# A change to a kernel

A Trainium2 kernel in raw Bass. Each change is traced through the code before it is run; then its result is given, and at the end why.

## The inputs

From the reference program:

~~~python
D_MODEL = 1024
BATCH = 1
SEQ = 1024
DEPTH = 1
DEC_BATCH = 8
DEC_SEQ = 1
PAST_LEN = 1024
PAGE_SIZE = 128
N_META = 16
D_RWKV = D_MODEL // 2
RWKV_HEAD = 64
H_RWKV = D_RWKV // RWKV_HEAD
LORA_DECAY = 64
LORA_A = 64
LORA_GATE = 128
D_FOX = D_MODEL // 2
FOX_HEAD = 64
H_FOX = D_FOX // FOX_HEAD
D_FF = 4 * D_MODEL
Q_BLOCK = 128
D_SHIFT = 3 * D_RWKV + LORA_DECAY + LORA_A + LORA_GATE
D_FOX_IN = 3 * D_FOX + H_FOX
D_GATES = 2 * D_MODEL
D_IN = D_SHIFT + D_FOX_IN + D_GATES
RMS_EPS = 1e-6
GN_EPS = 64e-5
kernel_name = 'rwkv7_fox_gated_hybrid_step'
~~~

The reference program's inputs, by name, type and shape:

~~~text
x_prompt: float32 [1, 1024, 1024]
x_sample: float32 [8, 1, 1024]
state_shift: float32 [1, 8, 1792]
state_wkv: float32 [1, 8, 8, 64, 64]
cache_k: float32 [1, 80, 128, 8, 64]
cache_v: float32 [1, 80, 128, 8, 64]
cache_logf: float32 [1, 80, 128, 8]
page_table: int32 [8, 8]
meta_tokens: float32 [16, 1024]
norm_mix: float32 [1, 1024]
w_in: float32 [1, 1024, 5384]
mu_shift: float32 [1, 1792]
w0: float32 [1, 512]
w_decay_up: float32 [1, 64, 512]
a0: float32 [1, 512]
w_a_up: float32 [1, 64, 512]
w_g_up: float32 [1, 128, 512]
k_k: float32 [1, 512]
k_a: float32 [1, 512]
r_k: float32 [1, 8, 64]
ln_x_w: float32 [1, 512]
ln_x_b: float32 [1, 512]
b_forget: float32 [1, 8]
w_br_rwkv: float32 [1, 512, 1024]
w_br_fox: float32 [1, 512, 1024]
w_out: float32 [1, 1024, 1024]
norm_ffn: float32 [1, 1024]
w_ffn_up: float32 [1, 1024, 4096]
w_ffn_down: float32 [1, 4096, 1024]
norm_final: float32 [1024]
~~~

## The kernel

This version passes the check below. Parts that the changes do not touch are left out, as marked.

~~~python
from contextlib import ExitStack
import numpy as np
import concourse.bass as bass
from concourse import mybir
from concourse.alu_op_type import AluOpType as ALU
F32 = mybir.dt.float32
F32R = mybir.dt.float32r
I32 = mybir.dt.int32
ACT = mybir.ActivationFunctionType
AX = mybir.AxisListType
P = 128
D = 1024
KT = D // P
T_META, SEQ, DEC = 16, 1024, 8
TP = T_META + SEQ
TS = TP + DEC
TT = 1050
NG, G = 3, TT // 3
# ... lines 19 to 22 left out
HP = NH // 2
# ... lines 24 to 38 left out
PV_RW, PV_FOX, PV_GATE, PV_BR, PV_OUT, PV_FF = 7, 6, 8, 8, 4, 32
V_FOX0 = PV_RW
V_GATE0 = V_FOX0 + PV_FOX
V_BR0 = V_GATE0 + PV_GATE
V_OUT0 = V_BR0 + PV_BR
V_FF0 = V_OUT0 + PV_OUT
PAIRS = V_FF0 + PV_FF
N_UP = PV_FF // 2
V_DN0 = V_FF0 + N_UP
PV_FILL = PV_FOX + PV_GATE
# ... lines 49 to 51 left out
SB_COLS = 56904
class Order:
    def __init__(self, eng, sem):
        self.eng, self.sem, self.base, self.n = eng, sem, 0, 0
# ... lines 56 to 58 left out
        self.eng.wait_ge(self.sem, self.base + self.n)
    def enter(self, i, per, first=0):
        self.outer, self.per = self.base + self.n, per
        self.base, self.n = i * per + (self.outer - first * per), 0
    def leave(self, count):
# ... lines 64 to 78 stand in the diff
        def sem(name):
            return ctx.enter_context(nc.semaphore(name))
        ctx.enter_context(nc.sbuf_tensor("sb", [P, SB_COLS], F32))
        sb_at = nc.sbuf_base - 4 * SB_COLS
# ... lines 83 to 86 left out
        gate_dram = nc.dram_tensor("gate_dram", [2 * KT, P, TT], F32, kind="Internal").ap()
# ... lines 88 to 91 left out
        def own(name, at, *dims, dtype=F32):
            assert at + int(np.prod(dims)) <= SB_COLS
            return nc.alloc_sbuf_tensor_at(name, [P, *dims], dtype, offset=sb_at + 4 * at).ap()
        placed = 0
        def keep_tensor(name, *dims):
# ... lines 97 to 101 left out
        W = keep_tensor("weights", 2, D)
# ... lines 103 to 107 left out
        par = keep_tensor("params", V_ALL)
        lfT = keep_tensor("log_forget", TT)
        ht_at = placed
        HT = keep_tensor("normed", KT, TT)
        FX = keep_tensor("fox", 12, TT)
# ... lines 113 to 115 left out
        def view(at, *dims):
            n = int(np.prod(dims))
            assert ar <= at and at + n <= SB_COLS, (at, n)
            v = arena[:, at - ar:at - ar + n]
            if len(dims) == 2:
                v = v.rearrange("p (a b) -> p a b", a=dims[0])
            if len(dims) == 3:
                v = v.rearrange("p (a b c) -> p a b c", a=dims[0], b=dims[1])
            if len(dims) == 4:
                v = v.rearrange("p (a b c d) -> p a b c d", a=dims[0], b=dims[1], c=dims[2])
            return v
        class Region:
            def __init__(self, at, n):
                self.at, self.end = at, at + n
# ... lines 130 to 137 left out
        XT = view(ar, KT, TT)
# ... lines 139 to 142 left out
        ar_end = SB_COLS - HP * TT - 8 * HP * DEC
# ... lines 144 to 153 left out
        w_in = [sem("w_in0"), sem("w_in1")]
        unit_done = sem("unit_done")
        evac = [sem("evac0"), sem("evac1")]
        act_order, dve_order = sem("act_order"), sem("dve_order")
        out_stored, kv_stored, sh_stored = sem("out_stored"), sem("kv_stored"), sem("sh_stored")
        sp_stored = sem("sp_stored")
        sq_ready, sq_added = sem("sq_ready"), sem("sq_added")
# ... lines 161 to 177 stand in the diff
        end_done, end_added, end_squared = sem("end_done"), sem("end_added"), sem("end_squared")
        norms = []
        for n in range(2):
            norms.append((own(f"squares{n}", ar + KT * TT, 2, TT), view(ar + (KT + 2) * TT, TT),
                          view(rw_end + KT * TT if n == 0 else ar + (KT + 3) * TT, TT)))
        norms.append((norms[1][0], norms[1][1], view(ar + (KT + 4) * TT, TT)))
# ... lines 184 to 188 left out
        wb_at = ar + -(-(KT + 5) * TT // 8) * 8
        WSB = [[own(f"wb_split{s}{h}", wb_at + (2 * s + h) * D if s + h < 2 else wl_at, D, dtype=F32R)
                for h in range(2)] for s in range(2)]
        yf_high = own("yf_high", ht_at, 2, HP, TT, dtype=F32R)
        YS = yf_high[:, 0], own("y_low", SB_COLS - HP * TT, HP, TT, dtype=F32R)
        FOXS = yf_high[:, 1], own("f_low", ht_at + KT * TT, HP, TT, dtype=F32R)
        MGS = (own("mg_high", wb_at + 3 * D, KT, TT, dtype=F32R),
               own("mg_low", ht_at + (KT + HP) * TT, KT, TT, dtype=F32R))
# ... lines 197 to 203 stand in the diff
            TSUM[name] = [[both[:, x, k] for k in range(KH)] for x in range(2)]
        end_a, end_b = own("tail_a", ht_at + 4 * KT * G, 4, G, dtype=F32R), \
            own("tail_b", SB_COLS - HP * TT - 760, 12, G, dtype=F32R)
        tails = [end_a[:, i] for i in range(4)] + [end_b[:, i] for i in range(12)]
# ... lines 208 to 223 stand in the diff
        fs_b = own("ff_tiles_b", wb_at + 3 * D, KT, TT, dtype=F32R)
        fs_c = own("ff_tiles_c", SB_COLS - HP * TT, HP, TT, dtype=F32R)
        at0 = [0, 1, 2, 3, 4, 5, 6, 7, 8, 9, 12, 13, 14, 15, 16, 17]
# ... lines 227 to 232 stand in the diff
        def tile_of(x, k):
# ... lines 234 to 240 stand in the diff
                pe.wait_ge(evac[s], v - filled if filled else v)
            for k in range(nk):
                if ready is not None:
                    ready(k)
                for wh, xh in ((0, 0), (0, 1), (1, 0)):
                    for g in range(NG):
                        n = min(G, TS - g * G)
# ... lines 248 to 253 stand in the diff
            if not isinstance(v, int) or v > 0:
                act.wait_ge(unit_done, 2 * v + s - 1)
            act.copy(of[0][s][0], W[:, s]).then_inc(w_hi[s], 1)
        def dve_split(dve, v, s, of=BRO):
            dve.wait_ge(w_hi[s], v + (of[1] + 1))
            dve.tensor_tensor(of[0][s][1], W[:, s], of[0][s][0], ALU.subtract).then_inc(w_split[s], 1)
# ... lines 260 to 276 left out
        def act_rms(act, n):
# ... lines 278 to 283 left out
            act.activation(rstd, rstd, ACT.Exp, scale=-0.5).then_inc(rms_ready[n], 1)
        def dve_add_square(dve, n, k, slot):
# ... lines 286 to 289 left out
            dve.tensor_tensor(sqsum, sqsum, sq[:, slot], ALU.add).then_inc(sq_added, 1)
# ... lines 291 to 295 left out
        def normed0(dve, k):
            h = HT[:, k, :] if isinstance(k, int) else HT[:, bass.ds(k, 1), :].rearrange("p o n -> p (o n)")
            gain = par[:, V_NM + k:V_NM + k + 1] if isinstance(k, int) else par[:, bass.ds(k + V_NM, 1)]
            dve.scalar_tensor_tensor(h, h, gain, norms[0][2], ALU.mult, ALU.mult).then_inc(h_ready, 1)
        class Filler:
            def __init__(self, pe, v, ns=0, first=None):
                self.pe, self.v, self.ns, self.first = pe, v, ns, first
                late = [*range(NS, KT), *range(NS)] if ns or first else list(range(KT))
                self.left = [(s, g, i, k) for s in range(2) for g in range(NG)
                             for i, k in enumerate(late[::-1] if ns and (NG * s + g) % 2 else late)]
            def run(self, n=None):
                for s, g, i, k in self.left[:n]:
                    m = NG * s + g
                    at = slice(g * G, (g + 1) * G)
                    if i == 0:
                        if g == 0 and self.ns:
                            self.pe.wait_ge(wf_done[s], self.v - V_FOX0)
                        elif g == 0:
                            self.pe.wait_ge(w_in[s], 16 * self.v + 16)
                        self.pe.wait_ge(sub_read, 2 * NG * self.v + (m + 1 - 2 * NG * V_FOX0))
                    if m == 0 and self.first is not None and k < NS:
                        self.pe.wait_ge(self.first, k + 1)
# ... lines 318 to 325 left out
                    if i == KT - 1:
                        last.then_inc(unit_done if g == NG - 1 else sub_done, 1)
# ... lines 328 to 546 left out
        MG = FX[:, HP:3 * HP, :]
# ... lines 548 to 555 left out
        def _(sp):
# ... lines 557 to 607 left out
            def load_lf(n):
                dst = lfp[:, :, n] if isinstance(n, int) else lfp[:, :, bass.ds(n, 1)].rearrange("p g o h -> p (g o) h")
# ... lines 610 to 621 left out
            def keep_kv(c, s):
                t = 2 * (c - C_FOX) + s
                dst, src = (A["o_kv"][:, t, :], FX[:, HP + t, :]) if isinstance(c, int) else \
# ... lines 625 to 643 left out
            def sp_gate(x, s):
                sp.wait_ge(sub_read, 2 * NG * x + (2 * NG * PV_FOX + NG * s + NG + 2))
                dst = gate_dram[2 * x + s] if isinstance(x, int) else gate_dram[bass.ds(2 * x + s, 1)]\
# ... lines 647 to 742 left out
            def gates_back(n):
                for s in range(2):
                    src = gate_dram[2 * n + s] if isinstance(n, int) else gate_dram[bass.ds(2 * n + s, 1)]\
                        .rearrange("o p n -> (o p) n")
                    sp.dma_start(GR[:, s], src).then_inc(g_back[s], 16)
            def reload(v, s):
                sp.wait_ge(w_split[s], v + (PV_RW - V_BR0))
# ... lines 750 to 774 left out
            def store_a(n):
                sp.wait_ge(fu_act.sem, fu_act.after(n, "sqa"))
                sp.dma_start(ff_dram[2 * n], RA[n % 2][:, 0:TS]).then_inc(ra_st[n % 2], 16)
            def store_b(n):
                sp.wait_ge(fu_act.sem, fu_act.after(n, "sqb"))
                sp.dma_start(ff_dram[2 * n + 1], RB[n % 2][:, 0:TS]).then_inc(rb_st[n % 2], 16)
            def load_ff(c, k):
                n = (KT * c + k) // 2
# ... lines 783 to 792 stand in the diff
                if n < N_UP - 1:
                    store_a(n)
            for k in range(KT):
                sp.wait_ge(fu_pe.sem, fu_pe.after(N_UP - 1, FS_FREE[k]))
# ... lines 797 to 800 left out
            for c in range(FF_CH):
                for j in range(KT // 2):
# ... lines 803 to 806 left out
                    if c + 1 < FF_CH:
                        if j == 0 and c == 0:
                            sp.wait_ge(fu_dve.sem, fu_dve.after(N_UP - 1, "gb"))
                            sp.wait_ge(fu_pe.sem, fu_pe.after(N_UP - 1, "gb"))
                        if j == 0 and c:
                            sp.wait_ge(unit_done, 2 * (V_DN0 + KT // 2 * c))
# ... lines 813 to 823 left out
        def _(pe):
            def first_tile(k, s):
                if k == 0:
                    pe.wait_ge(w_split[s], 1)
# ... lines 828 to 832 left out
                if k == KT - 1:
                    last.then_inc(unit_done, 1)
# ... lines 835 to 846 left out
            def key_sums(n0):
                def ready(k):
# ... lines 849 to 861 left out
            pe.wait_ge(evac[0], PV_RW)
# ... lines 863 to 1255 left out
            pe_unit_split(pe, V_BR0, 0, YS, lambda k: pe.wait_ge(y_split, k + 1), of=BRO, nk=HP)
            pe.wait_ge(da_step, 11)
            pe_unit_split(pe, V_BR0, 1, FOXS, lambda k: pe.wait_ge(f_split, k + 1), of=BRO, nk=HP)
            with pe.Fori(V_BR0 + 1, V_OUT0) as v:
                pe_unit_split(pe, v, 0, YS, of=BRO, nk=HP)
# ... lines 1261 to 1269 stand in the diff
            def s_wait(n, name):
                pe.wait_ge(us_lo, len(S_ORDER) * n + S_ORDER.index(name) + 1)
            def product(n, name, weights, bank, more=False):
                for k in range(KH):
# ... lines 1274 to 1280 left out
            def tail_group(n, name, weights, bank):
                for k in range(KT):
                    if n == 0:
                        t_wait("g2", k)
                    for wh, xh in ((0, 0), (0, 1), (1, 0)):
                        last = pe.matmul(PS[:, bank, 0:TS - 2 * G], weights[wh][:, k * P:(k + 1) * P],
                                         TEND[xh][k][:, 0:TS - 2 * G], start=(k == 0 and wh + xh == 0),
                                         stop=(k == KT - 1 and wh == 1))
                fu_pe.done(last, name)
            def half(ws, x):
                return [w[:, x * KH * P:(x + 1) * KH * P] for w in ws]
            for n in range(N_UP):
                pe.wait_ge(w_split[0], V_FF0 + n + (PV_RW - V_BR0 + 1))
                if n:
                    pe.wait_ge(fu_dve.sem, fu_dve.after(n - 1, "ga"))
                else:
                    pe.wait_ge(evac[0], V_FF0 - PV_FILL)
                tail_group(n, "ga", WUP[0], 0)
                s_wait(n, "s5")
                if n:
# ... lines 1301 to 1306 stand in the diff
                    pe.wait_ge(fu_dve.sem, fu_dve.after(n - 1, "c11"))
                product(n, "p1", SSUM["s1"], 2)
                pe.wait_ge(fu_act.sem, fu_act.after(n, "e5"))
# ... lines 1310 to 1320 stand in the diff
                product(n, "p7", SSUM["s7"], 2, more=True)
                s_wait(n, "s2")
                pe.wait_ge(fu_act.sem, fu_act.after(n, "e4"))
                product(n, "p2", SSUM["s2"], 3, more=True)
                s_wait(n, "s6")
                if n:
                    pe.wait_ge(fu_dve.sem, fu_dve.after(n - 1, "c22"))
# ... lines 1328 to 1334 stand in the diff
                pe_unit_split(pe, v0, 0, x, lambda k: pe.wait_ge(ff_ready, KT * c + (k + 1)))
                pe_unit_split(pe, v0, 1, x)
                with pe.Fori(1, KT // 2 - (c == FF_CH - 1)) as j:
                    pe_unit_split(pe, j + v0, 0, x)
                    pe_unit_split(pe, j + v0, 1, x)
# ... lines 1340 to 1358 left out
            pe.wait_ge(w_split[1], PAIRS - PV_FILL)
            pe.wait_ge(evac[1], PAIRS - 1 - PV_FILL)
            pe_end(0, 0, KT)
            pe_end(1, 0, KT)
            pe.wait_ge(evac[0], PAIRS - PV_FILL)
# ... lines 1364 to 1369 left out
        def _(act):
# ... lines 1371 to 1374 left out
            for k in range(KT):
                act.wait_ge(tile_in[k], 16)
                act.activation(H0[0][:, k], HT[:, k, :], ACT.Identity,
                               scale=par[:, V_NM + k:V_NM + k + 1]).then_inc(h0_hi, 1)
# ... lines 1379 to 1395 left out
            for p in range(HP):
                act.activation(YT[:, p, :], YT[:, p, :], ACT.Exp, scale=-0.5).then_inc(kinv_made, 1)
# ... lines 1398 to 1401 left out
            act.copy(g3(f_part), grp(0)).then_inc(f_kept, 1)
# ... lines 1403 to 1442 left out
            def act_chunk(c, gates, early=True):
# ... lines 1444 to 1502 left out
                for p in range(HP):
                    ch_act.done(act.activation(YTc[:, p], PS[:, 0, p * C:(p + 1) * C], ACT.Identity,
                                               scale=par[:, V_LW + p:V_LW + p + 1],
# ... lines 1506 to 1549 left out
            for p in range(HP):
                act.activation(YD[:, p, 0:DEC], PS[:, 3, p * DEC:(p + 1) * DEC], ACT.Identity,
                               scale=par[:, V_LW + p:V_LW + p + 1],
                               bias=par[:, V_LB + p:V_LB + p + 1]).then_inc(ds_act, 1)
            gate_pair(PV_GATE - 1, range(NG, 2 * NG), more=False)
            def v_out(ts):
                for t in ts:
                    act.wait_ge(vt_ready, t + 1)
                    act.copy(vnat[0:C, t, :], PS[0:C, 4 + t % 2, :]).then_inc(vt_read, 1)
# ... lines 1559 to 1598 left out
            for k in range(HP):
                act.copy(YS[0][:, k], YT[:, k, :]).then_inc(yh_made, 1)
            act_split(act, V_BR0, 1, of=BRO)
            act.wait_ge(da_step, 11)
            for k in range(HP):
                act.copy(FOXS[0][:, k], FX[:, k, :]).then_inc(fh_made, 1)
# ... lines 1605 to 1614 left out
            def t_high(name, k):
                i = T_ORDER.index((name, k))
                nf = lambda t: par[:, V_NF + t:V_NF + t + 1]
                if name == "g2":
                    dst, src, scale = TEND[0][k][:, 0:TS - 2 * G], XT[:, k, 2 * G:TS], nf(k)
                elif name == "t5":
                    dst, src, scale = TSUM[name][0][k], XT[:, KH + k, G:2 * G], nf(KH + k)
                elif name == "t2":
                    dst, src, scale = TSUM[name][0][k], XT[:, k, 0:G], nf(k)
                elif name in ("t1", "t4", "t3"):
                    r = 3 * k + ("t1", "t4", "t3").index(name)
# ... lines 1626 to 1635 stand in the diff
                    act_split(act, j + (V_OUT0 + 1), s, of=BRO)
                if k >= KH:
                    if k > KH:
# ... lines 1639 to 1666 stand in the diff
            def square_b(n):
                act.wait_ge(fu_dve.sem, fu_dve.after(n, "gb"))
                fu_act.done(act.activation(RB[n % 2][:, 0:TS], RB[n % 2][:, 0:TS], ACT.Square), "sqb")
            def ff_high(c, k):
# ... lines 1671 to 1680 stand in the diff
                    a2_high(n)
                    square_b(n - 1)
# ... lines 1683 to 1720 stand in the diff
                    for k in range(KT // 2):
                        ff_high(0, k)
                act.wait_ge(fu_dve.sem, fu_dve.after(n, "ra"))
                fu_act.done(act.activation(RA[n % 2][:, 0:TS], RA[n % 2][:, 0:TS], ACT.Square), "sqa")
                if more:
                    s_high(n + 1, "s6")
# ... lines 1727 to 1735 left out
            for b in range(2):
                act.wait_ge(ra_st[b], 16 * (N_UP // 2))
                act.wait_ge(rb_st[b], 16 * (N_UP // 2))
            for j in range(KT // 2):
                for s in range(2):
# ... lines 1741 to 1743 left out
                    act.wait_ge(evac[s], v + 1 - PV_FILL)
# ... lines 1745 to 1756 left out
            def end_exp(g, count):
                act.wait_ge(rms_ready[2], count)
                part = rstd[:, g * G:(g + 1) * G]
                act.activation(part, part, ACT.Exp, scale=-0.5).then_inc(rms_ready[2], 1)
# ... lines 1761 to 1770 left out
        def _(dve):
# ... lines 1772 to 1775 left out
            for k in range(KT):
                dve.wait_ge(tile_in[k], 16)
                dve.wait_ge(h0_hi, k + 1)
                dve.scalar_tensor_tensor(H0[1][:, k], HT[:, k, :], par[:, V_NM + k:V_NM + k + 1],
                                         H0[0][:, k].bitcast(F32), ALU.mult, ALU.subtract).then_inc(h0_ready, 1)
# ... lines 1781 to 2035 left out
            def maxes(u, c):
# ... lines 2037 to 2043 left out
                for x, lo, hi, b in runs(u, c):
                    if x or hi == NC - u % HN:
                        dve.wait_ge(nc_masked, masks_upto[u])
                    for e in range(2):
# ... lines 2048 to 2050 left out
                        src = nc5[i % 2] if x else nc8[i % 2]
# ... lines 2052 to 2148 left out
            def low_y(k):
                dve.wait_ge(yh_made, k + 1)
                dve.tensor_tensor(YS[1][:, k], YT[:, k, :], YS[0][:, k], ALU.subtract).then_inc(y_split, 1)
# ... lines 2152 to 2165 left out
            dve.sem_inc(da_step, 1)
# ... lines 2167 to 2169 left out
            for k in range(HP):
                dve.wait_ge(fh_made, k + 1)
                dve.tensor_tensor(FOXS[1][:, k], FX[:, k, :], FOXS[0][:, k], ALU.subtract).then_inc(f_split, 1)
            dve.sem_inc(sg_used, 2)
            with dve.Fori(0, KT) as n:
                for s in range(2):
                    dst = MG[:, bass.ds(n, 1), :].rearrange("p o n -> p (o n)") if s == 0 else gtmp
                    dve.wait_ge(sg_ready, 2 * n + (s + 1))
                    dve.wait_ge(unit_done, 2 * n + (2 * V_BR0 + s + 1))
                    dve.tensor_tensor(g3(dst), g3(SG[:, s]), grp(s), ALU.mult).then_inc(evac[s], 1)
                    dve.wait_ge(evac[s], n + (V_BR0 - PV_FILL + 1))
                    dve.sem_inc(sg_used, 1)
# ... lines 2182 to 2184 left out
                dst = MG[:, tile, :].rearrange("p o n -> p (o n)")
                dve.tensor_tensor(dst, dst, gtmp, ALU.add).then_inc(mg_ready, 1)
                dve_split(dve, n + (V_BR0 + 1), 1, of=BRO)
                dve.wait_ge(mgh_made, n + 1)
                dve.tensor_tensor(MGS[1][:, tile, :].rearrange("p o n -> p (o n)"), dst,
                                  MGS[0][:, tile, :].rearrange("p o n -> p (o n)"), ALU.subtract).then_inc(mg_split, 1)
# ... lines 2191 to 2193 left out
            def residual(j, unit, s):
                dst = g3(XT[:, bass.ds(2 * j + s, 1), :].rearrange("p o n -> p (o n)"))
                dve.wait_ge(unit_done, unit)
                dve.tensor_tensor(dst, dst, grp(s), ALU.add).then_inc(evac[s], 1)
            def t_parts(t):
                nf = par[:, V_NF + KH + t:V_NF + KH + t + 1]
                dve.wait_ge(ut_g, t + 1)
                if t:
                    dve.wait_ge(ut_lo, T_ORDER.index(("t3", t - 1)) + 1)
                for i, (at, x, op) in enumerate(((1, 0, ALU.add), (0, 0, ALU.subtract), (1, 1, ALU.subtract))):
                    dve.scalar_tensor_tensor(t_raw[i], XT[:, KH + t, at * G:(at + 1) * G], nf, g_raw[:, x],
                                             ALU.mult, op).then_inc(ut_raw, 1)
            def t_low(name, k):
                i = T_ORDER.index((name, k))
                nf = lambda t: par[:, V_NF + t:V_NF + t + 1]
                dve.wait_ge(ut_hi, i + 1)
                if name == "g2":
                    parts_ = TEND[1][k], XT[:, k, 2 * G:TS], nf(k), TEND[0][k]
                elif name == "t5":
                    parts_ = TSUM[name][1][k], XT[:, KH + k, G:2 * G], nf(KH + k), TSUM[name][0][k]
                elif name == "t2":
                    parts_ = TSUM[name][1][k], XT[:, k, 0:G], nf(k), TSUM[name][0][k]
                elif name in ("t1", "t4", "t3"):
# ... lines 2217 to 2228 stand in the diff
                if k < KT - 1:
                    dve_split(dve, j + (V_OUT0 + 1), s, of=BRO)
                if k >= KH:
                    dve.wait_ge(evac[s], j + (V_OUT0 - PV_FILL + 1))
                    t_parts(k - KH)
# ... lines 2234 to 2261 stand in the diff
                                                     rstd1[:, 2 * G:TS], ALU.max, ALU.mult), name)
            def rectified(n, name, dst, after):
                dve.wait_ge(fu_dve.sem, fu_dve.after(n, after))
                fu_dve.done(dve.scalar_tensor_tensor(dst[:, 0:2 * G], dst[:, 0:2 * G], 0.0, rstd1[:, 0:2 * G],
                                                     ALU.max, ALU.mult), name)
            def ff_low(c, k):
                dve.wait_ge(ff_hi, KT * c + k + 1)
# ... lines 2269 to 2293 stand in the diff
                if n:
                    tail_out(n - 1, "gb", RB[(n - 1) % 2], 5)
                    a_low(n, 1)
                if n >= 2:
                    dve.wait_ge(ra_st[n % 2], 16 * (n // 2))
                tail_out(n, "ga", RA[n % 2], 0)
                if more:
                    for s_ in range(2):
# ... lines 2302 to 2312 stand in the diff
                dve.wait_ge(fu_pool.sem, fu_pool.after(n, "d"))
                fu_dve.done(dve.tensor_tensor(RA[n % 2][:, 0:G], PS[:, 2, 0:G], e_keep[:, 0], ALU.add), "c11")
# ... lines 2315 to 2323 stand in the diff
                dve.wait_ge(fu_pool.sem, fu_pool.after(n, "f3"))
                if n >= 2:
                    dve.wait_ge(rb_st[n % 2], 16 * (n // 2))
                fu_dve.done(dve.tensor_tensor(RB[n % 2][:, G:2 * G], PS[:, 4, 0:G], e_keep[:, 1], ALU.add), "c22")
# ... lines 2328 to 2334 stand in the diff
            for k in range(KT // 2, KT):
                ff_low(0, k)
            dve_split(dve, V_DN0, 1)
            def dve_down(c, j, s):
# ... lines 2339 to 2345 left out
            for b in range(2):
                dve.wait_ge(ra_st[b], 16 * (N_UP // 2))
                dve.wait_ge(rb_st[b], 16 * (N_UP // 2))
# ... lines 2349 to 2357 left out
            def end_add(g):
                part = XT[:, KT - 1, g * G:(g + 1) * G]
                dve.wait_ge(end_done, g + 1)
                dve.tensor_tensor(part, part, PS[:, NG + g, 0:G], ALU.add).then_inc(end_added, 1)
            def end_normed(g, count, tiles):
                at = slice(g * G, (g + 1) * G)
                dve.wait_ge(rms_ready[2], count)
                for k in tiles:
                    if k == KT - 1:
                        dve.wait_ge(end_added, g + 1)
                    dve.scalar_tensor_tensor(HT[:, k, at], XT[:, k, at], par[:, V_NL + k:V_NL + k + 1],
                                             norms[2][2][:, at], ALU.mult, ALU.mult).then_inc(out_made, 1)
# ... lines 2370 to 2377 left out
        def _(pool):
            pool.sem_inc(ch_pool.sem, 1)
# ... lines 2380 to 2401 left out
            pool.tensor_tensor(YD[:, :, 0:DEC], YD[:, :, 0:DEC], bg_col[:, 0:HP], ALU.add).then_inc(o_done, 1)
# ... lines 2403 to 2413 left out
            def next_masks(i, a):
                pool.wait_ge(tt_done, tt_upto[3 * (HN * i + a) + 2])
                down, up = (NC - 2 - a) * C, a * C
                pool.tensor_tensor(nc8[i % 2][0:C, :, down:down + C], nc8[i % 2][0:C, :, down:down + C],
                                   mask.to_broadcast([C, 2, C]), ALU.add)
                pool.tensor_copy(nc5[i % 2][0:C, :, up:up + C], nc8[i % 2][0:C, :, up:up + C]).then_inc(nc_masked, 1)
            first_masks(0)
            for i in range(HP):
                for a in range(HN):
                    if a + 1 < HN:
# ... lines 2424 to 2436 stand in the diff
                else:
# ... lines 2438 to 2448 stand in the diff
                combine(n, "d", e5, e4, e5, ALU.subtract, "e4")
                combine(n, "f2", e1, e1, e5, ALU.add)
                pool.wait_ge(fu_pool.sem, fu_pool.after(n, "f2"))
                combine(n, "f3", e1, e1, RB[n % 2][:, 0:G], ALU.subtract, "c21")
# ... lines 2453 to 2515 left out
    sp = o["o_sp"].reshape(2, HD, HP, HD).transpose(2, 0, 3, 1).reshape(NH, HD, HD)
# ... lines 2517 to 2536 left out
~~~

## The check

Each version is built for the chip and then run in the instruction-level simulator with its race detector on. The run must end, and the outputs must be finite and agree with the reference within bounds. A version can fail by a data race, a semaphore race, a deadlock, NaN or inf, wrong values, a read of memory that it has not written, or a refusal by the build. The simulator fills memory that was never written with NaN and refuses most reads of bytes that still belong to an earlier tile.

## Change 1, to the kernel above

~~~diff
--- before.py
+++ after.py
@@ -64,15 +64,19 @@
         assert self.n == self.per, ("steps in the loop's body", self.n, self.per)
         self.base, self.n = self.outer + count * self.per, 0
 class Steps:
-    def __init__(self, sem, names):
-        self.sem, self.names, self.next = sem, names, 0
+    def __init__(self, sem, names, first=None):
+        self.sem, self.names, self.next, self.first, self.order = sem, names, 0, first or names, first or names
     def after(self, c, name):
+        if self.first is not self.names and c == 0:
+            return self.first.index(name) + 2
         return c * len(self.names) + (self.names.index(name) + 2)
     def before(self, c):
         return c * len(self.names) + 1
     def done(self, ins, name):
-        assert self.names[self.next] == name, (self.names[self.next], name)
+        assert self.order[self.next] == name, (self.order[self.next], name)
         self.next = (self.next + 1) % len(self.names)
+        if self.next == 0:
+            self.order = self.names
         ins.then_inc(self.sem, 1)
 def build(nc, A):
     with ExitStack() as ctx:
@@ -161,17 +165,21 @@
         h_ready = sem("h_ready")
         ssum_ready, rms_ready = [sem(f"ssum_ready{n}") for n in range(3)], [sem(f"rms_ready{n}") for n in range(3)]
         sub_done, sub_read = sem("sub_done"), sem("sub_read")
-        fu_pe = Steps(sem("fu_pe"), ["ga", "p5", "p1", "p3", "p4", "p7", "p2", "p6", "gb"])
+        fu_pe = Steps(sem("fu_pe"), ["ga", "p5", "p1", "p3", "p4", "p7", "p2", "p6", "gb"],
+                      first=["ga", "p5", "gb", "p1", "p3", "p4", "p7", "p2", "p6"])
         fu_act = Steps(sem("fu_act"), ["e5", "e1", "c12", "e4", "c21", "sqa", "sqb"])
         fu_dve = Steps(sem("fu_dve"), ["ga", "c11", "ra", "c22", "rb", "gb"])
         fu_pool = Steps(sem("fu_pool"), ["f1", "d", "f2", "f3"])
         S_ORDER = ("s5", "s1", "s7", "s2", "s6")
         us_raw, us_hi, us_lo = sem("us_raw"), sem("us_hi"), sem("us_lo")
         ut_g, ut_raw, ut_sum, ut_hi, ut_lo = (sem(f"ut_{x}") for x in ("g", "raw", "sum", "hi", "lo"))
+        ut_sum7, mg_free = sem("ut_sum7"), sem("mg_free")
         T_ORDER = [("g2", k) for k in range(KT // 2)]
         for k in range(KT // 2):
+            if k == KT // 2 - 1:
+                T_ORDER += [("t2", 0), ("t2", 1)]
             T_ORDER += [("g2", KT // 2 + k), ("t5", k), ("t1", k), ("t4", k), ("t3", k)]
-        T_ORDER += [(name, k) for name in ("t7", "t2", "t6") for k in range(KT // 2)]
+        T_ORDER += [("t7", k) for k in range(KT // 2)] + [("t2", 2), ("t2", 3)] + [("t6", k) for k in range(KT // 2)]
         ra_st, rb_st = [sem("ra_st0"), sem("ra_st1")], [sem("rb_st0"), sem("rb_st1")]
         w_hi, w_split = [sem("w_hi0"), sem("w_hi1")], [sem("w_split0"), sem("w_split1")]
         out_made = sem("out_made")
@@ -197,7 +205,7 @@
         assert wb_at + 3 * D + KT * TT <= ar_end
         KH = KT // 2
         TS_AT = dict(zip(("t5", "t1", "t3", "t4"), range(ht_at, ht_at + 4 * KT * G, KT * G)))
-        TS_AT.update(zip(("t7", "t2", "t6"), range(ht_at + (KT + HP) * TT, ht_at + (2 * KT + HP) * TT, KT * G)))
+        TS_AT.update(zip(("t2", "t6", "t7"), range(ht_at + (KT + HP) * TT, ht_at + (2 * KT + HP) * TT, KT * G)))
         TSUM = {}
         for name, at in TS_AT.items():
             both = own(f"{name}_halves", at, 2, KH, G, dtype=F32R)
@@ -208,16 +216,19 @@
         TEND = [tails[0:KT], tails[KT:2 * KT]]
         g_raw = view(SB_COLS - 760, 2, G)
         t_raw = [lfT[:, i * G:(i + 1) * G] for i in range(3)]
-        s_at = wb_at + 2 * D
+        s_at = wb_at + 3 * D
         SSUM = {}
         for i, name in enumerate(("s5", "s1", "s7", "s2", "s6")):
             both = own(f"{name}_halves", s_at + i * D, 2, KH * P, dtype=F32R)
             SSUM[name] = [both[:, 0], both[:, 1]]
-        a2_halves = own("a2_halves", s_at + 5 * D, 2, D, dtype=F32R)
-        WUP = [WSB[0], [a2_halves[:, 0], a2_halves[:, 1]]]
-        s_raw = view(s_at + 7 * D, 2, KH * P)
-        e_keep = view(s_at + 8 * D, 3, G)
-        assert s_at + 8 * D + 3 * G <= ar_end and wb_at + 3 * D == s_at + D
+        WUP = WSB
+        e_keep = view(s_at + 5 * D, 3, G)
+        s_raws = view(s_at + 5 * D + 3 * G, 4, KH * P)
+        s_first = view(s_at + 2 * D, 2, KH * P)
+        t6_raw = t_raw + [g_raw[:, 1]]
+        assert s_at + 5 * D + 3 * G + 4 * KH * P <= ar_end
+        def s_raw(i):
+            return s_raws[:, i % 4] if i >= 2 else s_first[:, i]
         RA = [norms[1][0][:, 0], norms[1][1]]
         RB = [norms[1][0][:, 1], norms[2][2]]
         fs_a = own("ff_tiles_a", ht_at, 2 * KT + HP, TT, dtype=F32R)
@@ -227,6 +238,7 @@
         spare = [fs_a[:, i] for i in (10, 11, 18, 19)] + [fs_b[:, i] for i in range(KT)] + [fs_c[:, i] for i in range(HP)]
         FSC = [[[fs_a[:, at0[2 * k + x]] for k in range(KT)] for x in range(2)],
                [[spare[2 * k + x] for k in range(KT)] for x in range(2)]]
+        t7_raw = [norms[2][2][:, i * G:(i + 1) * G] for i in range(3)] + [g_raw[:, 0]]
         FS_FREE = ("p1", "p1", "p3", "p3", "p4", "p7", "p2", "p6")
         RWKV = parts(WS0), 0, 0
         BRO = WSB, PV_RW - V_BR0, PV_FILL
@@ -234,7 +246,7 @@
             return x[k] if isinstance(x, list) else x[:, k]
         yh_made, y_split, fh_made, f_split = sem("yh_made"), sem("y_split"), sem("fh_made"), sem("f_split")
         mgh_made, mg_split = sem("mgh_made"), sem("mg_split")
-        def pe_unit_split(pe, v, s, x, ready=None, of=BRO, nk=KT):
+        def pe_unit_split(pe, v, s, x, ready=None, of=BRO, nk=KT, freed=None):
             ws, shift, filled = of
             pe.wait_ge(w_split[s], v + (shift + 1))
             if not isinstance(v, int) or v > 0:
@@ -248,6 +260,8 @@
                         last = pe.matmul(PS[:, 3 * s + g, 0:n], ws[s][wh][:, k * P:(k + 1) * P],
                                          tile_of(x[xh], k)[:, g * G:g * G + n], start=(k == 0 and wh + xh == 0),
                                          stop=(k == nk - 1 and wh == 1))
+                if freed is not None and k < nk - 1:
+                    last.then_inc(freed, 1)
             last.then_inc(unit_done, 1)
         def act_split(act, v, s, of=BRO):
             act.wait_ge(w_in[s], 16 * (v + 1))
@@ -783,10 +797,9 @@
                 sp.wait_ge((rb_st if k % 2 else ra_st)[n % 2], 16 * (n // 2 + 1))
                 sp.dma_start(FSC[c % 2][1][k][:, 0:TS].bitcast(F32), ff_dram[KT * c + k]).then_inc(tile_in[k], 16)
             for n in range(N_UP):
-                for s in (1, 0):
+                sp.wait_ge(us_raw, len(S_ORDER) * (n + 1))
+                for s in range(2):
                     sp.wait_ge(w_split[s], V_FF0 + n + (PV_RW - V_BR0 + 1))
-                sp.wait_ge(us_lo, len(S_ORDER) * (n + 1))
-                for s in range(2):
                     load_w(V_FF0 + n + 1, s, wait=False)
                 if n:
                     store_b(n - 1)
@@ -1261,9 +1274,11 @@
                 pe_unit_split(pe, v, 1, FOXS, of=BRO, nk=HP)
             pe_unit_split(pe, V_OUT0, 0, MGS, lambda k: pe.wait_ge(mg_split, k + 1), of=BRO)
             pe_unit_split(pe, V_OUT0, 1, MGS, of=BRO)
-            with pe.Fori(V_OUT0 + 1, V_OUT0 + PV_OUT) as v:
+            with pe.Fori(V_OUT0 + 1, V_FF0 - 1) as v:
                 pe_unit_split(pe, v, 0, MGS, of=BRO)
                 pe_unit_split(pe, v, 1, MGS, of=BRO)
+            pe_unit_split(pe, V_FF0 - 1, 0, MGS, of=BRO)
+            pe_unit_split(pe, V_FF0 - 1, 1, MGS, of=BRO, freed=mg_free)
             pe.sem_inc(fu_pe.sem, 1)
             def t_wait(name, k):
                 pe.wait_ge(ut_lo, T_ORDER.index((name, k)) + 1)
@@ -1301,6 +1316,9 @@
                     pe.wait_ge(fu_act.sem, fu_act.after(n - 1, "c12"))
                 product(n, "p5", SSUM["s5"], 1)
                 if n == 0:
+                    pe.wait_ge(w_split[1], V_FF0 + (PV_RW - V_BR0 + 1))
+                    pe.wait_ge(evac[1], V_FF0 - PV_FILL)
+                    tail_group(0, "gb", WUP[1], 5)
                     pe_norm(pe, 1, (0, 1))
                 s_wait(n, "s1")
                 if n:
@@ -1310,11 +1328,9 @@
                 product(n, "p3", half(WUP[0], 0), 1, more=True)
                 if n == 0:
                     pe_norm(pe, 1, (2,))
-                pe.wait_ge(w_split[1], V_FF0 + n + (PV_RW - V_BR0 + 1))
                 if n:
+                    pe.wait_ge(w_split[1], V_FF0 + n + (PV_RW - V_BR0 + 1))
                     pe.wait_ge(fu_act.sem, fu_act.after(n - 1, "c21"))
-                else:
-                    pe.wait_ge(evac[1], V_FF0 - PV_FILL)
                 product(n, "p4", half(WUP[1], 1), 3)
                 s_wait(n, "s7")
                 pe.wait_ge(fu_act.sem, fu_act.after(n, "e1"))
@@ -1328,7 +1344,7 @@
                 product(n, "p6", SSUM["s6"], 4)
                 if n:
                     pe.wait_ge(fu_dve.sem, fu_dve.after(n - 1, "gb"))
-                tail_group(n, "gb", WUP[1], 5)
+                    tail_group(n, "gb", WUP[1], 5)
             pe.sem_inc(unit_done, 2 * N_UP)
             for c in range(FF_CH):
                 v0, x = V_DN0 + KT // 2 * c, FSC[c % 2]
@@ -1626,10 +1642,24 @@
                     act.wait_ge(ut_raw, r + 1)
                     dst, src, scale = TSUM[name][0][k], t_raw[r % 3], -1.0 if name == "t3" else 1.0
                 else:
-                    r = 3 * KH + KH * (name == "t6") + k
-                    act.wait_ge(ut_sum, r - 3 * KH + 1)
-                    dst, src, scale = TSUM[name][0][k], t_raw[r % 3], nf(KH + k if name == "t7" else k)
+                    if name == "t7" and k < 3:
+                        act.wait_ge(ut_sum7, k + 1)
+                    else:
+                        act.wait_ge(ut_sum, 1 if name == "t7" else k + 2)
+                    src = (t7_raw if name == "t7" else t6_raw)[k]
+                    dst, scale = TSUM[name][0][k], nf(KH + k if name == "t7" else k)
                 act.activation(dst, src, ACT.Identity, scale=scale).then_inc(ut_hi, 1)
+            def s_high(n, name):
+                i = len(S_ORDER) * n + S_ORDER.index(name)
+                act.wait_ge(us_raw, i + 1)
+                if n:
+                    act.wait_ge(fu_pe.sem, fu_pe.after(n - 1, "p" + name[1]))
+                act.copy(SSUM[name][0], s_raw(i)).then_inc(us_hi, 1)
+            def a2_high(n):
+                act.wait_ge(w_in[1], 16 * (V_FF0 + n + 1))
+                if n:
+                    act.wait_ge(fu_pe.sem, fu_pe.after(n - 1, "gb" if n > 1 else "p4"))
+                act.copy(WUP[1][0], W[:, 1]).then_inc(w_hi[1], 1)
             for k in range(KT):
                 j, s = divmod(k, 2)
                 if k < KT - 1:
@@ -1639,28 +1669,29 @@
                         act.wait_ge(ut_raw, 3 * (k - KH))
                     act.activation(g_raw.rearrange("p a b -> p (a b)"), XT[:, k - KH, 0:2 * G], ACT.Identity,
                                    scale=par[:, V_NF + k - KH:V_NF + k - KH + 1]).then_inc(ut_g, 1)
+                if k == KT - 1:
+                    act.wait_ge(mg_free, 1)
+                    s_high(0, "s5")
+                    act.wait_ge(mg_free, 2)
+                    s_high(0, "s1")
+                    act.wait_ge(mg_free, 3)
+                    t_high("t2", 0)
+                    t_high("t2", 1)
                 act.wait_ge(evac[s], j + (V_OUT0 - PV_FILL + 1))
                 t_high("g2", k)
                 if k >= KH:
                     t_high("t5", k - KH)
+                if k == KT - 1:
+                    act.wait_ge(unit_done, 2 * V_FF0)
+                    a2_high(0)
                 act_square(act, 1, k, s)
                 if k >= KH:
                     for name in ("t1", "t4", "t3"):
                         t_high(name, k - KH)
-            def s_high(n, name):
-                i = len(S_ORDER) * n + S_ORDER.index(name)
-                act.wait_ge(us_raw, i + 1)
-                act.wait_ge(fu_pe.sem, fu_pe.after(n - 1, "p" + name[1]) if n else 1)
-                act.copy(SSUM[name][0], s_raw[:, i % 2]).then_inc(us_hi, 1)
             def a1_high(n):
                 act.wait_ge(w_in[0], 16 * (V_FF0 + n + 1))
                 act.wait_ge(fu_pe.sem, fu_pe.after(n - 1, "p3"))
                 act.copy(WUP[0][0], W[:, 0]).then_inc(w_hi[0], 1)
-            def a2_high(n):
-                act.wait_ge(w_in[1], 16 * (V_FF0 + n + 1))
-                if n:
-                    act.wait_ge(fu_pe.sem, fu_pe.after(n - 1, "gb"))
-                act.copy(WUP[1][0], W[:, 1]).then_inc(w_hi[1], 1)
             def keep(n, name, slot, bank, step):
                 act.wait_ge(fu_pe.sem, fu_pe.after(n, step))
                 fu_act.done(act.copy(slot, PS[:, bank, 0:G]), name)
@@ -1671,10 +1702,8 @@
                 act.wait_ge(tile_in[k], 16 * (c + 2))
                 act.copy(FSC[c % 2][0][k][:, 0:TS], FSC[c % 2][1][k][:, 0:TS].bitcast(F32)).then_inc(ff_hi, 1)
             act.sem_inc(fu_act.sem, 1)
-            act.wait_ge(unit_done, 2 * V_FF0)
-            s_high(0, "s5")
-            s_high(0, "s1")
-            a2_high(0)
+            for k in range(3):
+                t_high("t7", k)
             for n in range(N_UP):
                 more = n + 1 < N_UP
                 if n:
@@ -1683,38 +1712,30 @@
                     act.wait_ge(fu_dve.sem, fu_dve.after(n - 1, "c22"))
                 keep(n, "e5", e_keep[:, 0], 1, "p5")
                 if n == 0:
+                    s_high(0, "s7")
+                    s_high(0, "s2")
+                    t_high("t7", 3)
+                    t_high("t2", 2)
+                    t_high("t2", 3)
+                    s_high(0, "s6")
                     act_rms(act, 1)
+                    for k in range(KH):
+                        t_high("t6", k)
                 keep(n, "e1", e_keep[:, 1], 2, "p1")
                 if n >= 2:
                     act.wait_ge(ra_st[n % 2], 16 * (n // 2))
                 keep(n, "c12", RA[n % 2][:, G:2 * G], 1, "p3")
-                if n == 0:
-                    for k in range(KH):
-                        t_high("t7", k)
-                    s_high(0, "s7")
-                if more and n:
+                if more:
                     a1_high(n + 1)
                     s_high(n + 1, "s5")
                     s_high(n + 1, "s1")
                 keep(n, "e4", e_keep[:, 2], 3, "p4")
-                if n == 0:
-                    for k in range(KH):
-                        t_high("t2", k)
-                    s_high(0, "s2")
-                    for k in range(KH):
-                        t_high("t6", k)
-                    s_high(0, "s6")
-                    a1_high(1)
-                    s_high(1, "s5")
-                    s_high(1, "s1")
-                elif more:
+                if more:
                     s_high(n + 1, "s7")
                 if n >= 2:
                     act.wait_ge(rb_st[n % 2], 16 * (n // 2))
                 keep(n, "c21", RB[n % 2][:, 0:G], 3, "p2")
                 if more:
-                    if n == 0:
-                        s_high(1, "s7")
                     s_high(n + 1, "s2")
                 else:
                     a1_high(N_UP)
@@ -2217,12 +2238,33 @@
                     r = 3 * k + ("t1", "t4", "t3").index(name)
                     parts_ = TSUM[name][1][k], t_raw[r % 3], -1.0 if name == "t3" else 1.0, TSUM[name][0][k]
                 else:
-                    r = 3 * KH + KH * (name == "t6") + k
-                    parts_ = TSUM[name][1][k], t_raw[r % 3], nf(KH + k if name == "t7" else k), TSUM[name][0][k]
+                    raw = (t7_raw if name == "t7" else t6_raw)[k]
+                    parts_ = TSUM[name][1][k], raw, nf(KH + k if name == "t7" else k), TSUM[name][0][k]
                 dst, src, scale, high = parts_
                 n = src.shape[-1]
                 dve.scalar_tensor_tensor(dst[:, 0:n], src, scale, high[:, 0:n].bitcast(F32), ALU.mult, ALU.subtract)\
                    .then_inc(ut_lo, 1)
+            lo_k, hi_k = slice(0, KH * P), slice(KH * P, D)
+            S_OF = {"s5": ((0, lo_k), (0, hi_k), ALU.add), "s1": ((0, lo_k), (1, hi_k), ALU.add),
+                    "s7": ((0, hi_k), (1, hi_k), ALU.subtract), "s2": ((1, lo_k), (1, hi_k), ALU.add),
+                    "s6": ((1, lo_k), (0, lo_k), ALU.subtract)}
+            def s_sum(n, name):
+                i = len(S_ORDER) * n + S_ORDER.index(name)
+                (s0, at0_), (s1, at1_), op = S_OF[name]
+                if i >= 6:
+                    dve.wait_ge(us_lo, i - 3)
+                dve.tensor_tensor(s_raw(i), W[:, s0, at0_], W[:, s1, at1_], op).then_inc(us_raw, 1)
+            def s_low(n, name):
+                i = len(S_ORDER) * n + S_ORDER.index(name)
+                dve.wait_ge(us_hi, i + 1)
+                dve.tensor_tensor(SSUM[name][1], s_raw(i), SSUM[name][0], ALU.subtract).then_inc(us_lo, 1)
+            def a_low(n, s):
+                dve.wait_ge(w_hi[s], V_FF0 + n + (PV_RW - V_BR0 + 1))
+                dve.tensor_tensor(WUP[s][1], W[:, s], WUP[s][0], ALU.subtract).then_inc(w_split[s], 1)
+            def t_sum(name, k):
+                t = KH + k if name == "t7" else k
+                dst = (t7_raw if name == "t7" else t6_raw)[k]
+                dve.tensor_tensor(dst, XT[:, t, 0:G], XT[:, t, G:2 * G], ALU.add).then_inc(ut_sum, 1)
             for k in range(KT):
                 j, s = divmod(k, 2)
                 residual(j, k + (2 * V_OUT0 + 1), s)
@@ -2234,28 +2276,23 @@
                 t_low("g2", k)
                 if k >= KH:
                     t_low("t5", k - KH)
+                if k == KT - 1:
+                    a_low(0, 1)
                 dve_add_square(dve, 1, k, s)
                 if k >= KH:
                     for name in ("t1", "t4", "t3"):
                         t_low(name, k - KH)
+                if k == KT - 2:
+                    dve.wait_ge(w_in[0], 16 * (V_FF0 + 1))
+                    dve.wait_ge(mg_free, 3)
+                    s_sum(0, "s5")
+                    dve.wait_ge(w_in[1], 16 * (V_FF0 + 1))
+                    s_sum(0, "s1")
+                    s_low(0, "s5")
+                    s_low(0, "s1")
+                    t_low("t2", 0)
+                    t_low("t2", 1)
             rstd1 = norms[1][2]
-            lo_k, hi_k = slice(0, KH * P), slice(KH * P, D)
-            S_OF = {"s5": ((0, lo_k), (0, hi_k), ALU.add), "s1": ((0, lo_k), (1, hi_k), ALU.add),
-                    "s7": ((0, hi_k), (1, hi_k), ALU.subtract), "s2": ((1, lo_k), (1, hi_k), ALU.add),
-                    "s6": ((1, lo_k), (0, lo_k), ALU.subtract)}
-            def s_sum(n, name):
-                i = len(S_ORDER) * n + S_ORDER.index(name)
-                (s0, at0_), (s1, at1_), op = S_OF[name]
-                if i >= 2:
-                    dve.wait_ge(us_lo, i - 1)
-                dve.tensor_tensor(s_raw[:, i % 2], W[:, s0, at0_], W[:, s1, at1_], op).then_inc(us_raw, 1)
-            def s_low(n, name):
-                i = len(S_ORDER) * n + S_ORDER.index(name)
-                dve.wait_ge(us_hi, i + 1)
-                dve.tensor_tensor(SSUM[name][1], s_raw[:, i % 2], SSUM[name][0], ALU.subtract).then_inc(us_lo, 1)
-            def a_low(n, s):
-                dve.wait_ge(w_hi[s], V_FF0 + n + (PV_RW - V_BR0 + 1))
-                dve.tensor_tensor(WUP[s][1], W[:, s], WUP[s][0], ALU.subtract).then_inc(w_split[s], 1)
             def tail_out(n, name, dst, bank):
                 dve.wait_ge(fu_pe.sem, fu_pe.after(n, name))
                 fu_dve.done(dve.scalar_tensor_tensor(dst[:, 2 * G:TS], PS[:, bank, 0:TS - 2 * G], 0.0,
@@ -2269,25 +2306,24 @@
                 raw = FSC[c % 2][1][k][:, 0:TS]
                 dve.tensor_tensor(raw, raw.bitcast(F32), FSC[c % 2][0][k][:, 0:TS], ALU.subtract).then_inc(ff_ready, 1)
             dve.sem_inc(fu_dve.sem, 1)
-            for s_ in range(2):
-                dve.wait_ge(w_in[s_], 16 * (V_FF0 + 1))
-            s_sum(0, "s5")
-            s_sum(0, "s1")
-            s_low(0, "s5")
-            s_low(0, "s1")
+            dve.wait_ge(unit_done, 2 * V_FF0)
             s_sum(0, "s7")
             s_sum(0, "s2")
-            a_low(0, 1)
-            for k in range(KH):
+            s_sum(0, "s6")
+            dve.wait_ge(ut_raw, 3 * KH)
+            t_sum("t7", 3)
+            for k in range(3):
                 t_low("t7", k)
             s_low(0, "s7")
-            s_sum(0, "s6")
             for k in range(KH):
-                t_low("t2", k)
+                t_sum("t6", k)
+            t_low("t7", 3)
             s_low(0, "s2")
+            t_low("t2", 2)
+            t_low("t2", 3)
+            s_low(0, "s6")
             for k in range(KH):
                 t_low("t6", k)
-            s_low(0, "s6")
             dve_rms(dve, 1)
             for n in range(N_UP):
                 more = n + 1 < N_UP
@@ -2302,11 +2338,12 @@
                         dve.wait_ge(w_in[s_], 16 * (V_FF0 + n + 2))
                     s_sum(n + 1, "s5")
                     s_sum(n + 1, "s1")
+                    s_sum(n + 1, "s7")
                     a_low(n + 1, 0)
                     s_low(n + 1, "s5")
                     s_low(n + 1, "s1")
-                    s_sum(n + 1, "s7")
                     s_sum(n + 1, "s2")
+                    s_sum(n + 1, "s6")
                 else:
                     a_low(N_UP, 0)
                 dve.wait_ge(fu_pe.sem, fu_pe.after(n, "p7"))
@@ -2315,9 +2352,11 @@
                 rectified(n, "ra", RA[n % 2], "c11")
                 if more:
                     s_low(n + 1, "s7")
-                    s_sum(n + 1, "s6")
                     s_low(n + 1, "s2")
                 else:
+                    dve.wait_ge(fu_act.sem, fu_act.after(n, "c12"))
+                    dve.wait_ge(fu_dve.sem, fu_dve.after(n, "ra"))
+                    dve.sem_inc(evac[0], N_UP)
                     for k in range(KT // 2):
                         ff_low(0, k)
                 dve.wait_ge(fu_pe.sem, fu_pe.after(n, "p6"))
@@ -2328,7 +2367,6 @@
                 rectified(n, "rb", RB[n % 2], "c22")
                 if more:
                     s_low(n + 1, "s6")
-            dve.sem_inc(evac[0], N_UP)
             tail_out(N_UP - 1, "gb", RB[(N_UP - 1) % 2], 5)
             dve.wait_ge(fu_dve.sem, fu_dve.after(N_UP - 1, "gb"))
             dve.sem_inc(evac[1], N_UP)
@@ -2424,13 +2462,9 @@
                         next_masks(i, a)
                     if a == 2 and i + 1 < HP:
                         first_masks(i + 1)
-            def t_sum(name, k):
-                r = 3 * KH + KH * (name == "t6") + k
-                before = T_ORDER.index(("t3", KH - 1)) + 1 if r < 3 * KH + 3 else \
-                    T_ORDER.index(("t7" if r - 3 < 4 * KH else "t6", (r - 3) % KH)) + 1
-                pool.wait_ge(ut_lo, before)
-                t = KH + k if name == "t7" else k
-                pool.tensor_tensor(t_raw[r % 3], XT[:, t, 0:G], XT[:, t, G:2 * G], ALU.add).then_inc(ut_sum, 1)
+            for k in range(3):
+                pool.wait_ge(evac[(KH + k) % 2], (KH + k) // 2 + (V_OUT0 - PV_FILL + 1))
+                pool.tensor_tensor(t7_raw[k], XT[:, KH + k, 0:G], XT[:, KH + k, G:2 * G], ALU.add).then_inc(ut_sum7, 1)
             def combine(n, name, dst, a, b, op, step=None):
                 if step is not None:
                     pool.wait_ge(fu_act.sem, fu_act.after(n, step))
@@ -2438,11 +2472,6 @@
                     pool.wait_ge(fu_pool.sem, fu_pool.after(n, "d"))
                 fu_pool.done(pool.tensor_tensor(dst, a, b, op), name)
             pool.sem_inc(fu_pool.sem, 1)
-            pool.wait_ge(unit_done, 2 * V_FF0)
-            for k in range(KH):
-                t_sum("t7", k)
-            for k in range(KH):
-                t_sum("t6", k)
             for n in range(N_UP):
                 e5, e1, e4 = (e_keep[:, i] for i in range(3))
                 combine(n, "f1", e1, e1, RA[n % 2][:, G:2 * G], ALU.add, "c12")
~~~

### Trace

1. Hunks in order.
 - `Steps`: a `first` order for trip 0 (`after`, `done`).
 - Semaphores: `fu_pe` gets a first order with "gb" third; new `ut_sum7`, `mg_free`; `T_ORDER` puts ("t2",0), ("t2",1) ahead of ("g2",7).
 - `TS_AT`: the region at `ht_at + (KT + HP) * TT` goes from t7, t2, t6 to t2, t6, t7.
 - `s_at` from wb_at+2D to +3D; `WUP = WSB`; `s_first`, four-slot `s_raws`, `t6_raw`, `t7_raw`.
 - `pe_unit_split`: `freed` increments.
 - SP weight loads wait on `us_raw` instead of `us_lo`.
 - PE: last out unit unrolled with `mg_free`; tail "gb" moved forward in trip 0.
 - ACT, DVE: sums and splits reordered; `t_sum` moves to DVE apart from three t7 sums on Pool; `evac[0]` increment moved earlier.

2. Step counts. With the first order, trip 0 gives ga=2, p5=3, gb=4, p1=5, p3=6, p4=7, p7=8, p2=9, p6=10. Trip 1 starts at 9+2=11 for "ga". `pe.sem_inc(fu_pe.sem, 1)` gives the leading 1, so the counts join. `a2_high(1)` waits for trip 0's "p4"; both readers of WUP[1] in that trip, gb (4) and p4 (7), are at or before it. From trip 2 it waits for "gb", the last step. Closed.

3. `T_ORDER` against issue. ACT at k=7 issues t2(0), t2(1), g2(7), t5(3), t1, t4, t3, then t7(0..2), and in trip 0 t7(3), t2(2), t2(3), t6(0..3). DVE lows come in the same order, with t2(0), t2(1) at the end of k=6. Both match the list, so `ut_hi` and `ut_lo` indices hold.

4. Early writes into the merged-gate buffers. Do they overwrite tiles that the last out unit still reads? Relative to mg_high, s5 is 0..1023 (tile 0, `mg_free` 1), s1 is 1024..2047 (tiles 0 and 1, `mg_free` 2), and `s_first` is 2048..3071 (tiles 1 and 2, `mg_free` 3). In mg_low, t2 highs 0..699 and lows 1400..2099 lie in tiles 0 and 1, after `mg_free` 3. The Trainium skill says matmuls complete in program order, so each increment covers its tile. `a2_high(0)` and the t7 highs follow `act.wait_ge(unit_done, 2 * V_FF0)`. Closed.

5. Raw slots. i=2..5 use slots 2, 3, 0, 1; i=6 reuses slot 2 and waits us_lo≥3, which is low number 2 done; i=9 reuses slot 1 and waits 6, low of i=5. SSUM s7 covers `s_first`, but `s_high(0,"s7")` waits us_raw≥3, and that DVE sum is issued behind s5's and s1's lows on a FIFO engine. Space: s_at+5D+3G+4·512 is wb_at+11290, the same end as before (wb_at+2D+8D+3G).

6. Deadlock in trip 0? DVE `s_low(0,"s7")` needs ACT's s7 high, behind e5, behind PE p5, which needs only earlier lows. PE "gb" needs `w_split[1]` and `evac[1]`, both from k=7. ACT `act_rms` precedes the t6 highs while `dve_rms` follows the t6 lows; in the passing version ACT's t7 highs also came after `act_rms` and DVE's t7 lows before `dve_rms`, so `act_rms` cannot wait for `dve_rms`. `a1_high(1)` waits a load that needs us_raw≥5 and `w_split[0]`, all already met. No cycle appears. The banks of `pe_norm` are left out, so its meeting with bank 5 cannot be checked.

7. `evac[0]` moved. PE's first down unit writes banks 0..2. The increment follows waits for "c12" (bank 1's last reader) and "ra" (behind c11 on bank 2, and behind tail "ga" on bank 0), all for trip 15. Closed by those two waits.

8. `t7_raw` and `t6_raw`. Pool waits the residual's `evac` before reading XT tile 4+k. `t_sum("t7", 3)` waits ut_raw≥12 before overwriting g_raw[:,0]; t6 sums overwrite t_raw after `s_low(0,"s7")`, whose wait us_hi≥3 follows ACT's s7 high, which waited us_raw≥3 on a DVE sum issued behind the t3 lows. `ut_sum` is raised only by DVE, `ut_sum7` only by Pool, so no wait can be met by a foreign increment.

9. `TS_AT` against later users of that region. `fs_a` lies at ht_at with tiles of 1050 words. The region starts at 12·1050=12600, and each of its three sums is KT·G=2800 words. New layout:
 - t2: 12600..15399
 - t6: 15400..18199
 - t7: 18200..20999

 The down phase's first tiles use `at0 = [0, ..., 9, 12, 13, 14, 15, 16, 17]`, and `FSC[0][x][k]` is `fs_a[:, at0[2 * k + x]]`. So k=5 owns tiles 12, 13 (12600..14699); k=6 tiles 14, 15 (14700..16799); k=7 tiles 16, 17 (16800..18899).

10. What frees those tiles? `FS_FREE = ("p1", "p1", "p3", "p3", "p4", "p7", "p2", "p6")` is unchanged context, and SP does `sp.wait_ge(fu_pe.sem, fu_pe.after(N_UP - 1, FS_FREE[k]))` for each k. Under the old layout t7 was 12600..15399, t2 15400..18199 and t6 18200..20999: k=5 touched t7 only and waited p7; k=6 touched t7 and t2 and waited p2; k=7 touched t2 and t6 and waited p6. Each was exact.

11. Same waits under the new layout, trip 15. The raw load goes to `FSC[0][1][5]`, tile 13, words 13650..14699. t2 highs are 12600..13999 and lows 14000..15399, so tile 13 holds parts of both. SP waits for p7, at 15·9+5+2=142. PE runs p7, then `s_wait(n, "s2")`, the wait for "e4", then `product(n, "p2", SSUM["s2"], 3, more=True)`, which reads t2 and only at its end raises `fu_pe` to 143. Nothing in count 142 covers p2.

12. Could another wait hold the load back? In `load_ff(0, 5)`, n=2, so `rb_st[0]` must reach 16·2=32, met by the store of trip 2, long before. k=6 writes tile 15 (15750..16799), inside t6 highs (15400..16799), after p2 at 143, while p6 reads t6 later: a second instance. Lines 797 to 800 are left out; the wait chosen per k is the printed guard, and it names the wrong product. t2 is not rebuilt per trip, so p2 of trip 15 really needs those bytes.

13. Weighing. Steps 2 to 8 close apart from the unseen norm banks. Steps 9 to 12 leave a DMA write into SBUF bytes that a later matmul of the last trip still reads, with nothing printed ordering the two, on every schedule. Wrong values would be a consequence only if the bytes land in time; the unordered pair comes first. The forecast is a data race on the t2 halves (and the t6 halves) against the down-phase tile loads.

Verdict before the run: it fails with a data race (chance of passing: 6 in 100).

### Result

The version failed with a data race.

~~~text
RaceCondition: Single-core race (core 0)
WRITE(ff_tiles_a_87) without proper synchronization with prior op READ(t2_halves_77) which is PE instruction #10320, but this WRITE is only synchronized with PE instructions through #10308. The current op is SDMA packets on HWDGE queue of SP (qSPDynamicHW) engines 0,1,2,3,4,5,6,7,8,9,10,11,12,13,14,15 (#462 on engine 0).
Prior Instruction I-13958 :  PE Matmult out=[dt.float32@ps_set+1536:[[4096, 128], [1, 350]]] in=[dt.float32r@t2_halves_77_set+1050:[[2800, 128], [1, 350]], dt.float32r@s2_halves_85_set+896:[[1024, 128], [1, 128]]] start_tensor_calc=False stop_tensor_calc=True tile_size=(128, 128) tile_position=(0, 0)  update:S[fu_pe]++1
Current Instruction I-3101 :  SP DMACopy wait:S[rb_st0]>=32 out=[dt.float32@ff_tiles_a_87_set+13650:[[21000, 128], [1, 1048]]] in=[dt.float32@ff_dram_set+670720:[[1048, 128], [1, 1048]]] queue=qSPDynamicHW mode=Copy oob_is_err=True cce_op=AluOpType.bypass single_packet=False ant_dge_precooked=True  update:S[tile_in5]+=16
~~~

## Trying a fix

Step 11 found it: the refused write is `load_ff(0, 5)` at word 13650; #10308 ends p7, and the 12 matmuls of p2 end at #10320. `FS_FREE` must follow `TS_AT`: k=5 needs p2, k=6 (step 12) and k=7, both over t6, need p6.

~~~diff
--- before.py
+++ after.py
@@ -240,5 +240,5 @@
                [[spare[2 * k + x] for k in range(KT)] for x in range(2)]]
         t7_raw = [norms[2][2][:, i * G:(i + 1) * G] for i in range(3)] + [g_raw[:, 0]]
-        FS_FREE = ("p1", "p1", "p3", "p3", "p4", "p7", "p2", "p6")
+        FS_FREE = ("p1", "p1", "p3", "p3", "p4", "p2", "p6", "p6")
         RWKV = parts(WS0), 0, 0
         BRO = WSB, PV_RW - V_BR0, PV_FILL
~~~

Tiles 12 to 17 now wait for the last product that reads any byte under them; p7 precedes p6, so tile 17 is covered too. In trip 15 neither p2 nor p6 depends on down tiles 5 to 7, so no printed cycle arises. A hidden risk remains: `WUP[1]` is now `WSB[1]`, and the ACT split of the first down weights, likely in left-out lines, must follow the last "gb". Chance of passing: 83 in 100.

The patched version passed the check.

The pass confirms that the two changed entries of `FS_FREE` close the reported race and that no other fault stops this check; the patched version was not run on a chip. It cures the fault and keeps the whole change, giving up only the unsafe early loads for k=5 and k=6. The k=6 entry was not tested alone. The forecast's remark on the ACT split guesses at left-out lines.

## Why change 1 failed

A reload may overwrite a tile only after the last product that reads any byte under it. `FS_FREE` states that by product name, so each entry must be checked again when `TS_AT` changes; before the change, t7 lay first in the region and its own product freed the tile.

A chip is exposed too: the Trainium skill's architecture page says engines run in parallel, synchronize only through semaphores, and unsynced access to the same memory is a real hazard. No run on a chip is shown.

The trace in hindsight. Steps 9 to 11 decided it, and they hold. Step 12's second instance, tile 15 over the t6 highs, recounts but was not reported; the patched version covers it by making k=6 wait for p6. Step 6 left the banks of `pe_norm` open; the patched version keeps the early "gb", so its pass settles that doubt for the simulator only.

To carry over. When a change moves buffers inside a region that a later phase reuses, recompute which buffers each later tile covers and compare them with every wait or table that says which step frees that tile.
